# A change to a kernel

A Trainium2 kernel in Tile. Each change is traced through the code before it is run; then its result is given, and at the end why.

## The inputs

From the reference program:

~~~python
D_MODEL = 1024
BATCH = 1
SEQ = 512
DEPTH = 2
GRID_W = 64
CTX_LEN = 256
HEAD_DIM = 128
A_HEADS = 4
A_KV_HEADS = 2
B_HEADS = 4
B_KV_HEADS = 2
Q_WIDTH = (A_HEADS + B_HEADS) * HEAD_DIM
KV_WIDTH = 2 * (A_KV_HEADS + B_KV_HEADS) * HEAD_DIM
BLOCK = 128
WINDOW = 128
ROPE_THETA = 10000.0
FNET_GROUPS = 4
D_FF = 2816
CONV_W = 3
N_MOD = 6
N_ATTN_LAYERS = (DEPTH + 1) // 2
N_FOURIER_LAYERS = DEPTH // 2
EPS = 1e-6
kernel_name = "hybrid_dit_attn_fnet_convffn"
F32 = jnp.float32
_drawn_inputs = setup_inputs
def setup_inputs(seed: int = 0) -> dict:
    key = jax.random.key(seed)
    ks = jax.random.split(key, 17)
    def nrm(k, shape, scale):
        return jax.random.normal(k, shape, F32) * scale
    return {
        "x": nrm(ks[0], (BATCH, SEQ, D_MODEL), 1.0),
        "c": nrm(ks[1], (BATCH, D_MODEL), 1.0),
        "ctx": nrm(ks[2], (BATCH, CTX_LEN, D_MODEL), 1.0),
        "c_ctx": nrm(ks[3], (D_MODEL,), 1.0),
        "mod_w": nrm(ks[4], (DEPTH, D_MODEL, N_MOD * D_MODEL), 0.5 * D_MODEL ** -0.5),
        "mod_b": nrm(ks[5], (DEPTH, N_MOD * D_MODEL), 0.02),
        "norm_g": 1.0 + nrm(ks[6], (DEPTH, 4, D_MODEL), 0.02),
        "attn_w_in": nrm(ks[7], (N_ATTN_LAYERS, D_MODEL, Q_WIDTH + KV_WIDTH), D_MODEL ** -0.5),
        "attn_w_out": nrm(ks[8], (N_ATTN_LAYERS, Q_WIDTH, D_MODEL), Q_WIDTH ** -0.5),
        "q_norm_g": 1.0 + nrm(ks[9], (N_ATTN_LAYERS, HEAD_DIM), 0.02),
        "k_norm_g": 1.0 + nrm(ks[10], (N_ATTN_LAYERS, HEAD_DIM), 0.02),
        "sink": nrm(ks[11], (N_ATTN_LAYERS, B_HEADS), 0.5),
        "fourier_w_out": nrm(ks[12], (N_FOURIER_LAYERS, D_MODEL, D_MODEL), D_MODEL ** -0.5),
        "ffn_w_up": nrm(ks[13], (DEPTH, D_MODEL, 2 * D_FF), D_MODEL ** -0.5),
        "ffn_conv_w": nrm(ks[14], (DEPTH, CONV_W, 2 * D_FF), CONV_W ** -0.5),
        "ffn_conv_b": nrm(ks[15], (DEPTH, 2 * D_FF), 0.02),
        "ffn_w_down": nrm(ks[16], (DEPTH, D_FF, D_MODEL), D_FF ** -0.5),
    }
def setup_inputs(seed=0):
    import zlib
    import numpy as np
    out = dict(_drawn_inputs(seed))
    spreads = {}
    factors = {'norm_g': 3.229, 'q_norm_g': 8.0, 'k_norm_g': 8.0, 'sink': 64.0, 'ffn_conv_b': 5.395}
    for name, (base, spread) in spreads.items():
        noise = np.random.default_rng([zlib.crc32(name.encode()), seed]).standard_normal(out[name].shape)
        drawn = base * np.exp(spread * noise) if base else spread * noise
        out[name] = __import__('jax').numpy.asarray(drawn.astype(out[name].dtype))
    for name, factor in factors.items():
        out[name] = (out[name] * factor).astype(out[name].dtype)
    return out
~~~

## The kernel

This version passes the check below. Parts that the changes do not touch are left out, as marked.

~~~python
import math
from contextlib import ExitStack, contextmanager
import numpy as np
import concourse.bass as bass
import concourse.tile as tile
from concourse import mybir
from concourse._compat import with_exitstack
F32 = mybir.dt.float32
F32R = mybir.dt.float32r
BF16 = mybir.dt.bfloat16
I32 = mybir.dt.int32
AF = mybir.ActivationFunctionType
ALU = mybir.AluOpType
AX = mybir.AxisListType
PSUM = bass.MemoryType.PSUM
P = 128
D = 1024
KC = D // P
T = 512
TT = T // P
HT = T // 2
TC = 256
NK = TC + T
DFF = 2816
NF = DFF // P
GROUPS = [[(0, 8), (8, 6), (14, 8)], [(0, 4), (4, 6), (10, 6), (16, 6)]]
FIRST = 3
SUMS = [5, 7]
SEVEN = [(5, 6, 8, 10, 12, 14, 15, 17, 18, 20), (8, 9, 10, 11, 12, 13, 14, 15, 16, 17, 18, 19, 20, 21)]
GEMV = {0: (0, 5, 7), 1: (0, 2, 4, 6)}
DOWN = {8: 4, 9: 4, 10: 1, 11: 1, 12: 1, 13: 2, 14: 1, 15: 2, 16: 1, 17: 1, 18: 1, 19: 2, 20: 1, 21: 2}
NSKEW = [6, 5]
EPS = 1e-6
SCALE = P ** -0.5
NEG = -1e30
SK = 4
SW = 1
SWEEP = [3, 6]
GP = [1, 1]
BP = [4, 1]
SIDE = 16
STAT = 32
XW = 1088
CPAD, TPAD, ZPAD, UPAD = 32, 32, 32, 56
WPAD = 8
WARM = 36
HOT = [5, 5, 2]
HOT2 = [2, 2, 2]
START = ("M0 W0 R0 T0 B0 X0 W1 F00 X1 Q1 B1 M1 R1 T1 M2 F01 T2 F10 M3 F11 W2 T3 F20 Y2 M4 F21 T4 W3 F30 R2 F31 F02 F12 "
         "W4 F22 F32 M5 T5 W5 F40 F41 M6 T6 F42 W6 F50 F52 M7 T7 W7 F60 F62 F51 F61 F70 F71 F72")
FILL = [[1, 0, 1, 2, 1, 1, 1, 1],
# ... lines 52 to 58 left out
KEPT = 5
C_C, C_CC, C_MB, C_NG, C_CW, C_CB = 0, 8, 16, 112, 176, 440
C_SINK, C_ALL = 528, 532
K_ID, K_SEL, K_QD, K_ALL = 0, 128, 256, 260
@with_exitstack
def kernel_body(ctx: ExitStack, tc: tile.TileContext, a):
    nc = tc.nc
    V, S, G, PE, SY = nc.vector, nc.scalar, nc.gpsimd, nc.tensor, nc.sync
    cnt = [0]
    nbufs = {}
    def mk(pool, shape, dt=F32, tag=None, bufs=1):
        cnt[0] += 1
        n = nbufs.setdefault((id(pool), tag), (pool, bufs))[1]
        return pool.tile(shape, dt, tag=tag, name=f"{tag}_{cnt[0]}", bufs=n)
    @contextmanager
    def later(n):
        p = tc.cur_priority
        tc.cur_priority = p + n
        yield
        tc.cur_priority = p
    def f(ap):
        return ap.bitcast(F32)
    def mm3(out, ah, al, bh, bl, start, stop, skip=False):
        i = PE.matmul(out, lhsT=ah, rhs=bh, start=start, stop=False, skip_group_check=skip)
        PE.matmul(out, lhsT=ah, rhs=bl, start=False, stop=False, skip_group_check=skip)
        return i, PE.matmul(out, lhsT=al, rhs=bh, start=False, stop=stop, skip_group_check=skip)
    def follow(i, j):
        tc.add_manual_dep(i.ins, j.ins.name, mybir.DependencyInfo(
            mybir.DependencyClass.NoSync, mybir.DependencyReason.DATA), reason="order")
    fences = {}
    def fence():
        fences.clear()
        for i in nc.cur_bb.bb.instructions:
            fences[i.engine] = i.name
    def held(i):
        if i.ins.engine in fences:
            tc.add_manual_dep(i.ins, fences[i.ins.engine], mybir.DependencyInfo(
                mybir.DependencyClass.NoSync, mybir.DependencyReason.DATA), reason="fence")
    def split(h, l, src, eng=V):
        i = S.copy(out=h, in_=src), eng.tensor_tensor(out=l, in0=src, in1=f(h), op=ALU.subtract)
        for j in i:
            held(j)
    cp = ctx.enter_context(tc.tile_pool(name="cp", bufs=1))
    wp = ctx.enter_context(tc.tile_pool(name="wp", bufs=1))
    def raw(shape, src):
        t = mk(wp, shape, F32, "raw", 3)
        SY.dma_start(out=t, in_=src)
        return t
    def wpair(shape):
        if (id(wp), "wh") not in nbufs:
            mk(wp, [P, WPAD], F32, "wpad")
        return mk(wp, shape, F32R, "wh", 5), mk(wp, shape, F32R, "wl", 5)
    away = mk(ctx.enter_context(tc.tile_pool(name="dr", bufs=1, space=bass.MemoryType.DRAM)), [P, KC, T], F32, "away")
    cols = mk(cp, [P, C_ALL], F32, "cols")
    SY.dma_start(out=cols[:, :C_CW], in_=a["cols"][:, :C_CW])
    con = mk(cp, [P, K_ALL + 2], F32, "con")
    xT = mk(cp, [P, KC, T], F32, "xT")
    yT = mk(cp, [P, KC, T], F32, "yT")
    def two(tag):
        t = mk(cp, [P, KC * T + STAT], F32R, tag)
        return [t[:, o:o + KC * T].rearrange("p (k t) -> p k t", k=KC) for o in (0, STAT)]
    hh, hst = two("hh")
    ident = con[:, K_ID:K_ID + P]
    ones32 = mk(cp, [P, 32], F32, "ones32")
    hl, lst = two("hl")
    V.memset(ones32, 1.0)
    scol = cols[:, C_C:C_C + 16].rearrange("p (a b) -> p a b", a=2)
    eps = con[:, K_ALL:K_ALL + 1]
    once = con[:, K_ALL + 1:K_ALL + 2]
    V.memset(eps, EPS)
    mods = mk(cp, [P, 2, 6, KC], F32, "mods")
    der = mk(cp, [P, 2, 4, KC], F32, "der")
    def ng(l, i):
        return cols[:, C_NG + (l * 4 + i) * KC:C_NG + (l * 4 + i + 1) * KC]
    def newton(y, v, t):
        V.tensor_tensor(out=t, in0=y, in1=y, op=ALU.mult)
        V.scalar_tensor_tensor(out=t, in0=t, scalar=-0.5, in1=v, op0=ALU.mult, op1=ALU.mult)
        V.scalar_tensor_tensor(out=y, in0=t, scalar=1.5, in1=y, op0=ALU.add, op1=ALU.mult)
    def rsqrt(y, v, t):
        V.tensor_scalar(out=t.bitcast(I32), in0=v.bitcast(I32), scalar1=1, scalar2=None, op0=ALU.logical_shift_right)
        V.tensor_scalar(out=y.bitcast(I32), in0=t.bitcast(I32), scalar1=-1.0, scalar2=float(0x5F3759DF),
                        op0=ALU.mult, op1=ALU.add)
        for _ in range(3):
            newton(y, v, t)
    W4 = HT // 4
    def busy(ps, src, n):
        for _ in range(n):
            PE.matmul(ps[:32, :src.shape[1]], lhsT=ones32, rhs=src, start=True, stop=True)
    def stat_add(ps, sq, n, first, last):
        w = n // 4
        for j in range(4):
            PE.matmul(ps[32 * j:32 * j + 32, :w], lhsT=ones32, rhs=sq[:, j * w:(j + 1) * w], start=first, stop=last)
    def stat_x(ps, h, k):
        hs = halves[h]
        one = k > KC - 3
        if one or k % 2:
            sq = mk(cp, [P, T], F32, "sq", 2)
            n = 1 if one else 2
            S.activation(out=sq[:, :n * HT].rearrange("p (a b) -> p a b", a=n), in_=xT[:, k + 1 - n:k + 1, hs],
                         func=AF.Square)
            for i in range(n):
                with later(-10000 if i else 0):
                    stat_add(ps, sq[:, halves[i]], HT, i + 1 - n + k == 0, k == KC - 1)
    def rstd(ps):
        w = ps.shape[1]
        v, t, r = (mk(cp, [P, W4], F32, "st_" + c, n)[:, :w] for c, n in (("v", 2), ("t", 1), ("r", 1)))
        S.activation(out=r, in_=ps, func=AF.Abs_reciprocal_sqrt, bias=eps, scale=1.0 / D)
        V.tensor_scalar(out=v, in0=ps, scalar1=1.0 / D, scalar2=EPS, op0=ALU.mult, op1=ALU.add)
        V.tensor_tensor(out=t, in0=r, in1=r, op=ALU.mult)
        V.scalar_tensor_tensor(out=t, in0=t, scalar=-0.5, in1=v, op0=ALU.mult, op1=ALU.mult)
        V.scalar_tensor_tensor(out=v, in0=t, scalar=1.5, in1=r, op0=ALU.add, op1=ALU.mult)
        return v
    def stat_all(ps, sq, first, last):
        PE.matmul(ps[:, :HT], lhsT=ones32[:, :1].to_broadcast([P, P]), rhs=sq, start=first, stop=last)
    def rstd_all(ps):
        ps = ps[:, :HT]
        r, t, v = (mk(cp, [P, HT], F32, "md_t", 4) for _ in range(3))
        R = mk(cp, [P, HT], F32, "Rs", 3)
        S.activation(out=r, in_=ps, func=AF.Abs_reciprocal_sqrt, bias=eps, scale=1.0 / D)
        S.activation(out=v, in_=ps, func=AF.Identity, bias=eps, scale=1.0 / D)
        V.tensor_tensor(out=t, in0=r, in1=r, op=ALU.mult)
        V.scalar_tensor_tensor(out=t, in0=t, scalar=-0.5, in1=v, op0=ALU.mult, op1=ALU.mult)
        V.scalar_tensor_tensor(out=R, in0=t, scalar=1.5, in1=r, op0=ALU.add, op1=ALU.mult)
        return R
    def spread(r, pps, tag="misc"):
        Rs = mk(cp, [P, HT], F32, "Rs", 3)
        V.tensor_tensor(out=Rs.rearrange("p (j w) -> p j w", j=4), in0=r.unsqueeze(1).to_broadcast([P, 4, W4]),
                        in1=con[:, K_QD:K_QD + 4].unsqueeze(2).to_broadcast([P, 4, W4]), op=ALU.mult)
        R = mk(pps, [P, T], F32, tag, 2)
        PE.matmul(R[:, :HT], lhsT=con[:, K_SEL:K_SEL + P], rhs=Rs, start=True, stop=True)
        S.copy(out=Rs, in_=R[:, :HT])
        return Rs
    def stat_bcast(ps, pps, tag="misc"):
        return spread(rstd(ps[:, :W4]), pps, tag)
# ... lines 193 to 208 left out
    class YStat:
        def __init__(self, pool=None, direct=1, late=None):
            self.pool = pool
            self.late = late
            self.direct = direct
            self.acc = None
            self.n = [0, 0]
            self.ps = {}
            self.last = {0: [], 1: []}
        def add(self, pps, src, hs):
            sl = slice(hs[0] * HT, (hs[-1] + 1) * HT)
# ... lines 220 to 227 left out
            if self.late and hs == [1] and n >= KC - 3:
                sq = mk(self.late, [P, T], F32, "cv%d" % (n % 2), 2)
                S.activation(out=sq[:, sl], in_=src, func=AF.Square)
                self.last[1].append(sq)
                return
            if not (self.direct > 1 and n == KC - 1 and hs == [1]):
# ... lines 234 to 239 left out
            for h in hs:
                self.last[h].append(sq)
        def sums_all(self, pps, h):
            ps = mk(pps, [P, T], F32, "misc", 2)
            stat_all(ps, self.acc[:, halves[h]], True, False)
            stat_all(ps, self.last[h][0][:, halves[h]], False, True)
            return ps
        def sums(self, pps, h):
            for i, sqs in self.last.items():
                if sqs:
                    self.ps[i] = mk(pps, [P, T], F32, "misc", 2)
                    stat_add(self.ps[i], self.acc[:, halves[i]], HT, True, False)
                for sq in sqs:
                    stat_add(self.ps[i], sq[:, halves[i]], HT, False, sq is sqs[-1])
            self.last = {0: [], 1: []}
            return self.ps[h]
    def x_update(h, l, gi, R, k, eng=None):
        hs = halves[h]
        t = mk(cp, [P, HT], F32, "md_t", 4)
        m = V.scalar_tensor_tensor(out=t, in0=yT[:, k, hs], scalar=der[:, l, gi, k:k + 1], in1=R, op0=ALU.mult,
                               op1=ALU.mult)
        return m, (eng or (G if k % 2 else V)).tensor_tensor(out=xT[:, k, hs], in0=xT[:, k, hs], in1=t, op=ALU.add)
    def remod(h, am, bm, R, ks=range(KC), eng=None):
        hs = halves[h]
        mod_tiles([(hh[:, k, hs], hl[:, k, hs], xT[:, k, hs], am[:, k:k + 1], bm[:, k:k + 1]) for k in ks], R,
                  [yT[:, k, hs] for k in ks], eng)
    def boundary(ys, h, l, gi, pps, nxt=None, out=None):
        hs = halves[h]
        R = stat_bcast(ys.sums(pps, h), pps)
# ... lines 269 to 277 left out
        if nxt:
            R = stat_bcast(ps, pps)
# ... lines 280 to 282 left out
    class Plain:
        def __init__(self):
            self.acc = yT[:, 0, :]
            self.last = yT[:, KC - 1, :]
        def tiles(self, ys, h, l, gi, pps, am, urgent=False, eng=None, pe=False):
            hs = halves[h]
# ... lines 289 to 294 left out
            R = stat_bcast(ps, pps)
# ... lines 296 to 300 left out
            for k in range(KC):
                i = x_update(h, l, gi, R, k, eng)
                if urgent and k == 1:
                    follow(i[0], j)
                j = i[1]
                x = xT[:, k, hs]
# ... lines 307 to 311 left out
                else:
                    sq = mk(cp, [P, T], F32, "sq", 2)[:, :HT] if 0 < k < KC - 1 else (self.last if k else self.acc)[
                        :, hs]
                    S.activation(out=sq, in_=x, func=AF.Square)
# ... lines 316 to 319 left out
        def columns(self, h, pps):
            ps = mk(pps, [P, T], F32, "misc", 2)
            for i in range(2):
                t = 2 * h + i
                for n, s in enumerate((self.acc, self.last)):
                    PE.matmul(ps[:, 2 * i:2 * i + 2], lhsT=s[:, t * P:(t + 1) * P], rhs=ones32[:, :2], start=n == 0,
                              stop=n == 1)
            return rstd(ps[:, :4])
        def rows(self, h):
            return rstd(self.ps[:, h * W4:(h + 1) * W4])
    def derive(l, v):
        if v in (1, 4):
            V.scalar_tensor_tensor(out=der[:, l, v // 2, :], in0=mods[:, l, v, :], scalar=1.0, in1=ng(l, v // 2),
                                   op0=ALU.add, op1=ALU.mult)
        elif v in (2, 5):
            n = v // 2 + (v == 5)
            V.tensor_tensor(out=der[:, l, n, :], in0=mods[:, l, v, :], in1=ng(l, n), op=ALU.mult)
    def gemv_jobs(jobs, pps, away=None):
# ... lines 338 to 341 left out
        def load():
            if len(ws) < len(todo):
                l, v, kk = todo[len(ws)]
                src = a["mod_r"][6 * l + v - 2, kk]
                if not places:
                    ws.append(raw([P, 2, D], src))
                    return
                ws.append(places[len(ws) % 2])
                SY.dma_start(out=ws[-1], in_=src)
        if places:
# ... lines 352 to 377 left out
    def gemv_pair(l, v, pps, xp):
        w = [mk(xp.first, [P, D], F32, n, 4) for n in ("xh", "xl")]
        def load(kk):
            for i in range(2):
                SY.dma_start(out=w[i], in_=a["mod_r"][6 * l + v - 2, kk][:, i, :])
# ... lines 383 to 397 left out
    def gemv_end(l, v, acc, pps):
        ps = mk(pps, [P, T], F32, "misc", 2)
        for j in range(4):
            PE.matmul(ps[32 * j:32 * j + 32, :256], lhsT=ones32, rhs=acc[:, j * 256:(j + 1) * 256], start=True,
                      stop=True)
        rs = acc
        S.copy(out=rs[:, :256], in_=ps[:, :256])
        yield
        gemv_out(l, v, rs, pps)
    def gemv_out(l, v, rs, pps, tag="misc"):
        tp = mk(pps, [P, T], F32, tag, nbufs[id(pps), tag][1])
        for b in range(2):
            PE.transpose(out=tp[:, b * P:(b + 1) * P], in_=rs[:, b * P:(b + 1) * P], identity=ident)
        mo = C_MB + l * 48 + v * KC
        V.tensor_tensor(out=mods[:, l, v, :].rearrange("p (j b) -> p j b", b=2),
                        in0=tp[:, :256].rearrange("p (b j r) -> p j b r", b=2, r=32)[:, :, :, 0],
                        in1=cols[:, mo:mo + KC].rearrange("p (j b) -> p j b", b=2), op=ALU.add)
        derive(l, v)
    def gemv_early(jobs, places, accs, pps):
        ws = {}
        def load(n):
            if n < KC * len(jobs):
                (l, v), k = jobs[n // KC], n % KC
                ws[n] = places[n % len(places)]()
                SY.dma_start(out=ws[n], in_=a["mod_r"][6 * l + v - 2, k // 2][:, k % 2, :])
# ... lines 423 to 429 left out
        for n in range(KC * len(jobs)):
# ... lines 431 to 438 left out
            if k == KC - 1:
                ends.append(gemv_end(*jobs[n // KC], acc, pps))
            elif k in (1, 3):
                for e in ends:
# ... lines 443 to 447 left out
    def gemv_pe(pps):
        ps = mk(pps, [P, T], F32, "gm", 1)
        w = {}
        for k in range(KC):
            w[k] = raw([P, 2048], a["mod_p"][k])
            if k % 2:
                m = []
                for c in (k, k - 1):
                    for q in range(4):
                        with later(-10000 if m else 0):
                            m.append(PE.matmul(ps[32 * q:32 * q + 32, :], lhsT=spad[:, c, :],
                                               rhs=w[c][:, q * T:(q + 1) * T], start=c == 1, stop=c == KC - 2))
                        if c < k:
                            follow(m[-1], m[q])
            yield
        rs = mk(cp, [P, T], F32, "sq", 2)
# ... lines 464 to 467 left out
        V.tensor_tensor(out=mods[:, 0, 4:6, :].rearrange("p v k -> p (v k)").rearrange("p (j b) -> p j b", b=4),
                        in0=tp.rearrange("p (b j r) -> p j b r", b=4, r=32)[:, :, :, 0],
                        in1=cols[:, C_MB + 32:C_MB + 48].rearrange("p (j b) -> p j b", b=4), op=ALU.add)
# ... lines 471 to 473 left out
    def pump(it, n=1):
        for _ in range(n):
            next(it, None)
    def out_weights(u, xp):
        r = raw([P, KC, 256], a["w_out"][u])
        ws = []
        for i in range(2):
            wh, wl = (xp.weights if u >= 2 else wpair)([P, KC, P])
            split(wh, wl, r[:, :, i * P:(i + 1) * P])
            ws.append([(wh[:, k, :], wl[:, k, :]) for k in range(KC)])
        return ws
    with ExitStack() as es:
        ap = es.enter_context(tc.tile_pool(name="ap", bufs=1, reuse_waits="tile"))
        Q = yT.rearrange("p a b -> p (a b)").rearrange("p (t d) -> p t d", d=D)
        K = mk(ap, [P, 6, T], F32, "K")
# ... lines 489 to 498 left out
        def keys(kv, parts):
            b0 = 0
            for pt, n in parts:
                for b in range(n):
                    PE.transpose(out=pt[:, b * P:(b + 1) * P], in_=K[:, b0 + b, kv * P:(kv + 1) * P], identity=ident)
                split(kh[:, b0 * P:(b0 + n) * P], kl[:, b0 * P:(b0 + n) * P], pt[:, :n * P])
                b0 += n
        def values(kv):
            vh, vl = wpair([P, 6, P])
            split(vh, vl, Vv[:, :, kv * P:(kv + 1) * P])
            return vh, vl
        with ExitStack() as e1:
            pj = e1.enter_context(tc.tile_pool(name="pj", bufs=1, reuse_waits="tile"))
            pps = e1.enter_context(tc.tile_pool(name="pps", bufs=1, space=PSUM, reuse_waits="tile"))
# ... lines 513 to 517 left out
            def load_mod(c):
                if c == KC - 1:
                    for i in range(2):
                        SY.dma_start(out=tails[i], in_=a["mod_s"][c, :, 4 * i:4 * i + 4, :])
                    return
                if hold[c] is None:
                    hold[c] = raw([P, KC, 256], a["mod_s"][c])
                else:
                    SY.dma_start(out=hold[c], in_=a["mod_s"][c])
            kva = {}
            def load_kva(c):
                kva[c] = raw([P, 2, T], a["w_kva"][c])
            def load_x(o):
                for k in range(0, KC, 4):
                    SY.dma_start(out=xT[:, k:k + 4, halves[o]], in_=a["xT"][:, o, k:k + 4, :])
# ... lines 533 to 559 left out
            def mod_tile(c):
                w = [tails[k // 4][:, k % 4, :] if c == KC - 1 else hold[c][:, k, :] for k in range(KC)]
                ps = mk(pps, [P, T], F32, "misc", 2)
                for k in range(KC):
                    j = k % 4
                    PE.matmul(ps[32 * j:32 * j + 32, :256], lhsT=spad[:, k, :], rhs=w[k], start=k < 4,
                              stop=k >= 4)
                rs = mk(cp, [P, T], F32, "sq", 2)[:, :256]
                S.copy(out=rs, in_=ps[:, :256])
                mps[c] = ps, rs
            def mod_turn(c):
                ps, rs = mps.pop(c)
                for b in range(2):
                    PE.transpose(out=ps[:, (b + 2) * P:(b + 3) * P], in_=rs[:, b * P:(b + 1) * P], identity=ident)
                md = modc[:, c, :, :]
                V.reduce_sum(out=md, in_=ps[:, 256:].rearrange("p (b j r) -> p b r j", b=2, r=32)[:, :, 0:2, :],
                             axis=AX.X)
                V.tensor_tensor(out=md, in0=md, in1=cols[:, C_MB:C_MB + 16].rearrange("p (v k) -> p k v", v=2)[
                    :, c, :].unsqueeze(2).to_broadcast([P, 2, 2]), op=ALU.add)
                V.tensor_scalar(out=derc[:, c, :], in0=md[:, 1, :], scalar1=1.0, scalar2=ng(0, 0)[:, c:c + 1],
                                op0=ALU.add, op1=ALU.mult)
            sqx = mk(pj, [P, 6, HT], F32, "sqx")
            nsq = [0]
            def x_sums(src, n, eng=V, hot=0, ps=None, ks=range(KC)):
                if ps is None:
                    ps = mk(pps, [P, T], F32, "mm", 6)
                for k in ks:
                    sq = sqx[:, nsq[0] % 6, :]
                    nsq[0] += 1
                    if k % 2:
                        eng.tensor_tensor(out=sq[:, :n], in0=src[:, k, :], in1=src[:, k, :], op=ALU.mult)
                    else:
                        i = S.activation(out=sq[:, :n], in_=src[:, k, :], func=AF.Square)
                        if nsq[0] == 1:
                            follow(i, ahead)
                    stat_add(ps, sq, n, k == 0, k == KC - 1)
                busy(warm, sq[:, :n], hot)
# ... lines 597 to 630 left out
            def weights(c):
                if c % 2 == 0:
                    kw[c // 2] = wpair([P, 2, T])
                wh, wl = kw[c // 2]
                split(wh[:, c % 2, :], wl[:, c % 2, :], kva[c // 2][:, c % 2, :])
            ps0 = x_sums(xT[:, :, halves[0]], HT, V, HOT[0])
            def sums(i):
                ks = range(4 * i, 4 * i + 4)
                Rs[1] = x_sums(xT[:, :, halves[1]], HT, ps=Rs.get(1), ks=ks)
            def bcast(i, ps):
                Rs[i] = stat_bcast(ps, pps)
# ... lines 642 to 658 left out
            for s in START.split():
# ... lines 660 to 662 left out
                if pe:
                    if done is not None:
                        tc.add_manual_dep(pe[0], done, mybir.DependencyInfo(
                            mybir.DependencyClass.NoSync, mybir.DependencyReason.DATA), reason="order")
                    done = pe[-1].name
            S.activation(out=once, in_=modc[:, KC - 1, 0, 0:1], func=AF.Exp, scale=0.0)
            SY.dma_start(out=rope, in_=a["rope"])
            gqk = mk(cp, [P, HT], F32, "Rs", 3)
            SY.dma_start(out=gqk, in_=a["gqk"])
            mask = mk(cp, [P, HT], F32, "md_t", 4).rearrange("p (a b) -> p a b", a=2)
            SY.dma_start(out=mask, in_=a["mask"])
            V.tensor_copy(out=maskb, in_=mask)
            yf = yT.rearrange("p a b -> p (a b)").rearrange("p (n d) -> p n d", d=D)
            ce = []
            def context_place(i):
                if not ce:
                    ce.append(mk(pj, [P, KC, TC], F32, "cT").rearrange("p a b -> p (a b)").rearrange(
                        "p (n d) -> p n d", d=D))
                return ce[0][:, i, :]
            gate = gemv_early([(0, 2), (0, 3)], [lambda i=i: yf[:, i, :] for i in range(3)] + [
                lambda i=i: context_place(i) for i in range(2)],
                [yf[:, 3, :], sqx[:, 0:4, :].rearrange("p a b -> p (a b)")], pps)
            pump(gate)
            V.tensor_copy(out=identb, in_=ident)
            def roped(dst, src, t0, gcol, stats=None, last=G, first=False):
                n = src.shape[1]
                eng = V if gcol is None else last
                if stats is not None:
                    sq = mk(cp, [P, T], F32, "sq", 2)[:, :n * 256]
                    S.activation(out=sq.rearrange("p (t c) -> p t c", c=256), in_=src, func=AF.Square)
                if gcol is not None:
                    g = mk(cp, [P, T], F32, "sq", 2).rearrange("p (t c) -> p t c", t=2)[:, :n, :]
                    V.tensor_tensor(out=g.rearrange("p t (h d) -> p (t h) d", d=P),
                                    in0=src.rearrange("p t (h d) -> p (t h) d", d=P),
                                    in1=gqk[:, gcol:gcol + P].unsqueeze(1).to_broadcast([P, 2 * n, P]), op=ALU.mult)
                    src = g
                if stats is not None and not first:
                    V.reduce_sum(out=stats, in_=sq.rearrange("p (a d) -> p a d", d=P), axis=AX.X)
                t2 = mk(cp, [P, T], F32, "sq", 2).rearrange("p (t c) -> p t c", t=2)[:, :n, :]
                sv = src.rearrange("p t (h s d) -> p t h s d", s=2, d=64)
                tv = t2.rearrange("p t (h s d) -> p t h s d", s=2, d=64)
                for s in range(2):
                    eng.tensor_tensor(out=tv[:, :, :, s, :], in0=sv[:, :, :, 1 - s, :],
                                    in1=rope[:, 1, t0:t0 + n, s * 64:(s + 1) * 64].unsqueeze(2).to_broadcast(
                                        [P, n, 2, 64]), op=ALU.mult)
                d4 = dst.rearrange("p t (h d) -> p t h d", d=P)
                V.tensor_tensor(out=d4, in0=src.rearrange("p t (h d) -> p t h d", d=P),
                                in1=rope[:, 0, t0:t0 + n, :].unsqueeze(2).to_broadcast([P, n, 2, P]), op=ALU.mult)
                last.tensor_tensor(out=dst, in0=dst, in1=t2, op=ALU.add)
                if first:
                    V.reduce_sum(out=stats, in_=sq.rearrange("p (a d) -> p a d", d=P), axis=AX.X)
            kst = mk(pj, [P, 6, 2], F32, "kst")
            krs = mk(pj, [P, 12], F32, "krs")
            ktm = mk(pj, [P, 12], F32, "ktm")
            def k_out(dst, src, t0, is_ctx):
                if is_ctx:
                    S.copy(out=dst, in_=src)
                else:
                    roped(dst, src, t0, None)
            for ps, (sh, sl, t, b) in zip(acc, tiles):
                S.copy(out=Vv[:, b, 0:256], in_=ps[:, 256:512])
                src = ps[:, 0:256].unsqueeze(1)
                dst = K[:, b:b + 1, 0:256]
                if sh is ch:
                    sq = mk(cp, [P, T], F32, "sq", 2)[:, :256]
                    S.activation(out=sq, in_=src[:, 0, :], func=AF.Square)
                    V.tensor_tensor(out=dst.rearrange("p t (h d) -> p (t h) d", d=P),
                                    in0=src.rearrange("p t (h d) -> p (t h) d", d=P),
                                    in1=gqk[:, P:2 * P].unsqueeze(1).to_broadcast([P, 2, P]), op=ALU.mult)
                    V.reduce_sum(out=kst[:, b, :], in_=sq.rearrange("p (a d) -> p a d", d=P), axis=AX.X)
                else:
                    roped(dst, src, t, P, kst[:, b, :])
            kv = kst.rearrange("p a b -> p (a b)")
            V.tensor_scalar(out=kv, in0=kv, scalar1=1.0 / P, scalar2=EPS, op0=ALU.mult, op1=ALU.add)
            rsqrt(krs, kv, ktm)
            for b in range(6):
                for h in range(2):
                    sl_ = K[:, b, h * P:(h + 1) * P]
                    G.tensor_scalar(out=sl_, in0=sl_, scalar1=krs[:, 2 * b + h:2 * b + h + 1], scalar2=0.0,
                                    op0=ALU.mult, op1=ALU.add)
            def group_weights(g):
                r = raw([P, KC, 256], a["w_in"][g])
                out = []
                for i in range(2):
                    wh, wl = wpair([P, 4, 256])
                    split(wh, wl, r[:, 4 * i:4 * i + 4, :])
                    out.append((wh, wl))
                return out
            def project(ps, ws, sh, sl, t0):
                for i in range(2):
                    tk = slice((t0 + i) * P, (t0 + i + 1) * P)
                    for k in range(KC):
                        wh, wl = ws[k // 4]
                        mm3(ps[:, i, :], sh[:, k, tk], sl[:, k, tk], wh[:, k % 4, :], wl[:, k % 4, :], k == 0,
                            k == KC - 1)
                        if k % 2:
                            yield
            def q_out(qi, t0, ps):
                dst = Q[:, t0:t0 + 2, qi * 256:(qi + 1) * 256]
                if qi < 2:
                    first = qi == 0 and t0 == 2
                    with later(-10000 if first else 0):
                        roped(dst, ps, t0, 0, qst[:, qi, t0:t0 + 2, :].rearrange("p a b -> p (a b)"), V, first)
                else:
                    roped(dst, ps, t0, None)
                if qi < 2 and t0:
                    q, r = (v[:, qi, :, :].rearrange("p t h -> p (t h)") for v in (qst, qrs))
                    V.tensor_scalar(out=q, in0=q, scalar1=1.0 / P, scalar2=EPS, op0=ALU.mult, op1=ALU.add)
                    rsqrt(r, q, qtm)
                    V.tensor_scalar(out=qsc[:, 2 * qi:2 * qi + 2, :].rearrange("p h t -> p t h"),
                                    in0=qrs[:, qi, :, :], scalar1=SCALE, scalar2=None, op0=ALU.mult)
            blocks = [(hst, lst, 0, 2), (hst, lst, 2, 4), (ch, cl, 0, 0)]
            for g, kind in enumerate(["kb", "vb", "qa"]):
                ws = group_weights(g)
                if g == 2:
                    v_kv = []
                if g == 2:
                    w_q = group_weights(3)
                for sh, sl, t0, kb in (blocks if kind[0] != "q" else blocks[:2]):
# ... lines 782 to 790 left out
                    else:
                        if t0 == 0:
                            keys(0, [(mk(pps, [P, T], F32, "misc", 2), n) for n in (2, 4)])
                        else:
                            v_kv.append(values(0))
                        q_out(0, t0, ps)
            def queries(pps, ws):
                for qi in range(1, 4):
                    ws = ws or group_weights(qi + 2)
                    for t0 in (0, 2):
                        ps = mk(pps, [P, 2, 256], F32, "gm", 1)
                        yield from project(ps, ws, hst, lst, t0)
                        q_out(qi, t0, ps)
                    ws = None
        with ExitStack() as e2:
            at = e2.enter_context(tc.tile_pool(name="at", bufs=1, reuse_waits="tile"))
            aps = e2.enter_context(tc.tile_pool(name="aps", bufs=1, space=PSUM, reuse_waits="tile"))
# ... lines 808 to 824 left out
            def kept(head):
                return Q[:, :, head * P:(head + 1) * P], [v[:, head, :].rearrange("p (t d) -> p t d", d=P)
                                                          for v in (hh, hl)]
            def pv(head, Ps, vh, vl):
# ... lines 829 to 831 left out
                def turn(kt):
# ... lines 833 to 845 left out
                    tl[kt] = mk(at, [P, T], F32R, "tl", 2)
                    split(th[kt][:, c], tl[kt][:, c], pt[:, c])
                turn(0)
                turn(1)
# ... lines 850 to 859 left out
                else:
                    split(hh[:, head, :], hl[:, head, :], po)
                yield
            V.tensor_scalar(out=nsink, in0=cols[:, C_SINK:C_SINK + 4], scalar1=-1.0, scalar2=None, op0=ALU.mult)
            pend = iter(())
            def queries_t(head):
                qh = mk(at, [P, T], F32R, "qh", 1)
                ql = mk(at, [P, T], F32R, "ql", 1)
                pt = mk(aps, [P, T], F32, "PT", 2)
                for j in range(TT):
                    PE.transpose(out=pt[:, j * P:(j + 1) * P], in_=Q[:, j, head * P:(head + 1) * P],
                                 identity=ident)
                with later(-10000):
                    split(qh, ql, pt)
                return qh, ql
            qh, ql = queries_t(0)
            pump(rest, 12)
            for head in range(8):
# ... lines 878 to 883 left out
                for j in range(TT):
# ... lines 885 to 894 left out
                    else:
# ... lines 896 to 907 left out
                        reg, n = ps[:, 256:512 + nl], TC + nl
                    V.reduce_max(out=mx[:, 0:1], in_=reg, axis=AX.X)
                    if is_a:
                        sc = qsc[:, head, j:j + 1]
# ... lines 912 to 924 left out
                    G.tensor_scalar(out=pr[:, :n], in0=pr[:, :n], scalar1=mx[:, 4:5], scalar2=0.0,
                                    op0=ALU.mult, op1=ALU.add)
                    Ps.append(pr)
                    if j == 3 and head < 7:
                        if head % 2:
# ... lines 930 to 933 left out
                    if head % 2 and j == 1:
                        v_kv.append(values(kv + 1) if kv < 3 else None)
                    for i in range(2):
                        pump(pend)
                        pump(rest if head < 6 else gem0, FILL[head][2 * j + i])
                    i = 4 * (head - 6) + j
                    if 0 <= i < KEPT:
                        src, (dh, dl) = kept(i)
                        split(dh, dl, src, G)
                if head == 5:
                    pump(rest, 1000)
# ... lines 945 to 959 left out
    fx = ctx.enter_context(tc.tile_pool(name="fx", bufs=1, reuse_waits="tile"))
    pps = ctx.enter_context(tc.tile_pool(name="fps", bufs=1, space=PSUM, reuse_waits="tile"))
    n0 = (der[:, 0, 2, :], mods[:, 0, 3, :])
    n1 = (der[:, 1, 0, :], mods[:, 1, 0, :])
    n2 = (der[:, 1, 2, :], mods[:, 1, 3, :])
    def y_mm(pps, wts, movs, hs, last=True, ps=None):
        n = len(wts) - 1
        if ps is None:
            ps = mk(pps, [P, T], F32, "mm", 6)
            first = 0
        else:
            first = n
        sl = slice(hs[0] * HT, (hs[-1] + 1) * HT)
        m = []
        for h in hs:
            s = halves[h]
            for i in range(first, n + last):
                (wh, wl), (bh, bl) = wts[i], movs[i]
                m.append(mm3(ps[:, s], wh, wl, bh[:, s], bl[:, s], i == 0 and h == hs[0], i == n, len(hs) > 1))
        if first == 0 and len(hs) > 1:
            follow(m[len(m) // 2][0], m[0][0])
        return ps, sl
    def beside(pool, shape, tag):
        n, m = shape[1:]
        return mk(pool, [P, XW], F32R, tag, 4)[:, SIDE:SIDE + n * m].rearrange("p (a b) -> p a b", b=m)
    class Pairs:
        def __init__(self, es):
            self.first = es.enter_context(tc.tile_pool(name="x0", bufs=1, reuse_waits="tile"))
        def rest(self, es):
            self.pool = es.enter_context(tc.tile_pool(name="xp", bufs=1, reuse_waits="tile"))
            return self
        def pair(self, shape):
            return mk(self.first, shape, F32R, "xh", 4), mk(self.first, shape, F32R, "xl", 4)
        def spare(self, shape):
            return mk(self.pool, shape, F32R, "zh", 4), mk(self.pool, shape, F32R, "zl", 4)
        def weights(self, shape):
            return [beside(self.first, shape, n) for n in ("xh", "xl")]
        def spare_weights(self, shape):
            n, m = shape[1:]
            o = SIDE if n * m + SIDE <= 1024 else 0
            return [mk(self.pool, [P, 1024], F32R, t, 4)[:, o:o + n * m].rearrange("p (a b) -> p a b", b=m)
                    for t in ("zh", "zl")]
    def up_weights(l, pairs, fis, eng=V):
        for fi in fis:
            r = raw([P, 2, KC, P], a["w_up"][l, fi])
            for i in range(2):
                wh, wl = pairs([P, KC, P])
                split(wh, wl, r[:, i, :, :], eng)
                yield [(wh[:, k, :], wl[:, k, :]) for k in range(KC)]
    def up_weights_dma(l, pairs, fis):
        ws = [(pairs([P, KC, P]), a["w_up"][l, fi][:, i]) for fi in fis for i in range(2)]
        for (wh, wl), src in ws:
            G.dma_start(out=wh, in_=src)
        yield
        for i, ((wh, wl), src) in enumerate(ws):
            if i:
                G.dma_start(out=ws[i - 1][0][1], in_=ws[i - 1][1], accum_op=ALU.add)
            last = [j.name for j in nc.cur_bb.bb.instructions if j.engine == mybir.EngineType.Activation][-1]
            j = S.activation(out=wl, in_=f(wh), func=AF.Copy, scale=-1.0)
            tc.add_manual_dep(j.ins, last, mybir.DependencyInfo(
# ... lines 1020 to 1023 left out
    KH = KC // 2
    def blocks_of(v):
        return [[v[:, c * KH:(c + 1) * KH, h] for h in halves] for c in range(2)]
    def seven_inputs(xp):
# ... lines 1028 to 1035 left out
        for n, src in (("5", b11), ("6", b22), ("4", b21), ("7", b12)):
            b[n] = xp.spare([P, KH, HT])
            split(*b[n], src)
        return b
    def seven_weights(l, fi):
# ... lines 1041 to 1049 left out
        for names, src in (("1", a4[:, 0:1]), ("57", s[:, 0:2]), ("63", s[:, 2:4]), ("24", a4[:, 1::2])):
            wh, wl = wpair([P, len(names), KH, P])
            split(wh, wl, src)
            for i, n in enumerate(names):
                w[n] = wh[:, i], wl[:, i]
        return w
    def seven_products(l, fi, pps, bs):
# ... lines 1057 to 1060 left out
        def product(n, ps, h):
            (wh, wl), (bh, bl) = w[n], bs[n]
            new = id(ps) not in begun
            m = []
            for k in range(KH):
                m += mm3(ps[:, halves[h]], wh[:, k, :], wl[:, k, :], bh[:, k, :], bl[:, k, :], new and k == 0,
                         k == KH - 1, True)
            if new:
                begun[id(ps)] = m[-1]
            else:
                follow(m[0], begun[id(ps)])
        product("1", y, 1)
        S.copy(out=xs[:, :HT], in_=y[:, HT:])
# ... lines 1074 to 1080 left out
        V.tensor_tensor(out=x, in0=x, in1=xs, op=ALU.add)
        product("7", y, 1)
        S.copy(out=ys[:, :HT], in_=y[:, HT:])
        V.tensor_tensor(out=y, in0=y, in1=ys, op=ALU.add)
        return x, y
    def out_proj(xp, ys, ws):
        O = [(hh[:, k, :], hl[:, k, :]) for k in range(KC)]
        def part(d, hs):
            ps, sl = y_mm(pps, ws[d], O, hs)
            S.copy(out=yT[:, d, sl], in_=ps[:, sl])
            ys.add(pps, yT[:, d, sl], hs)
# ... lines 1092 to 1107 left out
    def ffn(l, xp, ready, pre, mid, gem, plain=None):
# ... lines 1109 to 1111 left out
        H = [(hh[:, k, :], hl[:, k, :]) for k in range(KC)]
        def up_mm(ps, w, sl):
            return [mm3(ps[:, sl], wh, wl, bh[:, sl], bl[:, sl], k == 0, k == KC - 1)
                    for k, ((wh, wl), (bh, bl)) in enumerate(zip(w, H))]
# ... lines 1116 to 1137 left out
        def gated(fi, cg, cv, f0):
            S.activation(out=cg, in_=cg, func=AF.Silu)
            V.tensor_tensor(out=cv, in0=cg, in1=cv, op=ALU.mult)
            if (fi - f0) % 2 == 0:
                gs["t"] = places.pop(0) if l and (f0 == 0 or f0 == 10 and fi < 14) else xp.pair([P, 2, T])
            gh, gl = (t[:, (fi - f0) % 2, :] for t in gs["t"])
            split(gh, gl, cv)
            gs[fi] = (gh, gl)
        def down_part(gi, w, g_, d, hs, ps=None, end=False):
            ps, sl = y_mm(pps, w, g_, hs, True, ps)
            if gi == 0:
                S.copy(out=yT[:, d, sl], in_=ps[:, sl])
            else:
                V.tensor_tensor(out=yT[:, d, sl], in0=yT[:, d, sl], in1=ps[:, sl], op=ALU.add)
            if end:
                ys.add(pps, yT[:, d, sl], hs)
        def down_weights(gi, nch, d, pairs):
            r = raw([P, nch, P], a["w_down%d%d" % (l, gi)][d])
            wh, wl = pairs([P, nch, P])
            split(wh, wl, r)
            return [(wh[:, c, :], wl[:, c, :]) for c in range(nch)]
        def down_tiles(gi, nch, g_):
            yield
            for d in range(KC):
                down_part(gi, down_weights(gi, nch, d, wpair), g_, d, [0, 1])
                pump(gem, d in GEMV.get(gi, ()))
                yield
        first = []
        def begin(us):
            for u in us:
                fi, i = divmod(u, 2)
                if u >= len(ready):
                    ready.extend(up_weights(l, xp.weights if u >= 4 and l == 0 else wpair, [fi]))
                first.append((fi, i, ready[u], mk(pps, [P, T], F32, "mm", 6) if plain is None or u < skew else None))
        def sweep(us, sl, ks=range(KC)):
            for k in ks:
                bh, bl = H[k]
                for u in us:
                    w, ps = first[u][2:]
                    mm3(ps[:, sl], w[k][0], w[k][1], bh[:, sl], bl[:, sl], k == 0, k == KC - 1)
# ... lines 1178 to 1184 left out
        else:
# ... lines 1186 to 1205 left out
            R = [plain.rows(0), None]
# ... lines 1207 to 1233 left out
        ncw = mk(cp, [P, 3, NF], F32, "ncw")
        V.tensor_scalar(out=ncw, in0=cols[:, C_CW + l * 132:C_CW + (l + 1) * 132].rearrange("p (t f) -> p t f", t=3)[
            :, :, NF:], scalar1=-1.0, scalar2=None, op0=ALU.mult)
# ... lines 1237 to 1266 left out
            def part(d, hs, ps=None):
                down_part(gi, ws[d], g_, d, hs, ps, end)
            def weights(d):
                ws[d] = down_weights(gi, nch, d, xp.spare_weights if end and 4 <= d < 7 else wpair)
# ... lines 1271 to 1293 left out
    def fourier_early(n):
        r = mk(wp, [P, n, 4, 2, P], F32, "raw", 3)
        for d in range(n):
            SY.dma_start(out=r[:, d], in_=a["w_f"][d])
        for d in range(n):
            wh, wl = wpair([P, 2, 4, P])
            for i, op in enumerate((ALU.add, ALU.subtract)):
                pm = mk(pps, [P, T], F32, "mm", 6).rearrange("p (g c) -> p g c", g=4)
                V.tensor_tensor(out=pm, in0=r[:, d, :, i, :], in1=r[:, d, :, 1 - i, :], op=op)
                split(wh[:, i], wl[:, i], pm)
            w_f.append((wh, wl))
    w_f = []
    def between(y):
        fourier_early(2)
        pump(plain.tiles(y, 0, 0, 3, pps, n1[0], False, V), 6)
# ... lines 1309 to 1315 left out
    with ExitStack() as es:
        up = es.enter_context(tc.tile_pool(name="up", bufs=1, reuse_waits="tile", side="right"))
        M1 = 258
        B = [mk(up, [P, 4, 256], F32R, "B%d" % i) for i in range(2)]
        A = [mk(up, [P, 4, 320], F32R, "A%d" % i)[:, :, :M1] for i in range(2)]
        N = [mk(up, [4, 320], F32R, "N%d" % i)[:, :M1] for i in range(2)]
        mk(up, [P, UPAD], F32, "upad")
        wk = es.enter_context(tc.tile_pool(name="wk", bufs=1, reuse_waits="tile", side="right"))
        zs = ExitStack()
        zp = zs.enter_context(tc.tile_pool(name="zp", bufs=1, reuse_waits="tile"))
# ... lines 1326 to 1328 left out
        Z = [mk(zp, [P, TT, 4, 256], F32R, "Z%d" % i) for i in range(2)]
# ... lines 1330 to 1353 left out
        def tables(h, r=None):
            if h == 0:
                for (th, tl), src in ((ct, lc), (st, ls)):
                    split(th[:, 0:2, :], tl[:, 0:2, :], src[:, 0:2, :], G)
                return
            for i in range(2):
                t = 2 * h + i
                rc = r[:, 2 * i:2 * i + 1]
                for (th, tl), src in ((ct, lc), (st, ls)):
                    S.activation(out=th[:, t, :], in_=src[:, t, :], func=AF.Copy, scale=rc)
                    V.scalar_tensor_tensor(out=tl[:, t, :], in0=src[:, t, :], scalar=rc, in1=f(th[:, t, :]),
                                           op0=ALU.mult, op1=ALU.subtract)
# ... lines 1366 to 1379 left out
        sums, ends = {}, {}
        def over_tokens(key, i, lhs, tab, ts, last=True):
            n = tab[0].shape[2]
            m = lhs[0].shape[2]
# ... lines 1384 to 1393 left out
            return ps
        def cosines(key, dst, lhs, ts, b):
            ps = over_tokens(key, 0, lhs, ct, ts)
            if ts[-1] == TT - 1:
                V.tensor_tensor(out=ps[:, 0:1], in0=ps[:, 0:1], in1=b, op=ALU.add)
                split(dst[0], dst[1], ps)
        def group(g, ts):
            cosines(g, [v[:, g, :] for v in A], [z[:, :, g, 0:P] for z in Z], ts, fb[:, g:g + 1])
            ps = over_tokens((g // 2,), g % 2, [z[:, :, g, P:] for z in Z], st, ts, g % 2 == 1)
            if ts[-1] == TT - 1 and g % 2:
                split(B[0][:, g - 1:g + 1, :], B[1][:, g - 1:g + 1, :],
                      sums[g // 2,].rearrange("p (a b) -> p a b", a=2))
        def fourier_weights(d):
            r = raw([P, 4, 2, P], a["w_f"][d])
            pm = (yT[:, 6:8, :] if d in (3, 5) else mk(cp, [P, 2, T], F32, "gacc")).rearrange(
                "p a (g c) -> p a g c", g=4)
            held(V.tensor_tensor(out=pm[:, 0, :, :], in0=r[:, :, 0, :], in1=r[:, :, 1, :], op=ALU.add))
            held(V.tensor_tensor(out=pm[:, 1, :, :], in0=r[:, :, 1, :], in1=r[:, :, 0, :], op=ALU.subtract))
            wh, wl = wpair([P, 2, 4, P])
            split(wh, wl, pm)
            return wh, wl
# ... lines 1415 to 1475 left out
    with ExitStack() as es:
# ... lines 1477 to 1487 left out
        R = rstd_all(ys.sums_all(pps, 1))
# ... lines 1489 to 1522 left out
    def colv(v):
        return np.asarray(v).reshape(-1, P).T
# ... lines 1525 to 1529 left out
    def chan(v):
        return v.T.reshape(KC, P, -1).transpose(1, 0, 2)
    w_in = i["attn_w_in"][0]
    hp = np.concatenate([perm, P + perm])
    def rows(cidx):
        return w_in[:, cidx].reshape(KC, P, -1)
# ... lines 1536 to 1557 left out
def kernel(**inputs):
# ... lines 1559 to 1564 left out
    for n, v in arrays.items():
        a[n[3:]] = nc.dram_tensor(n, v.shape, mybir.dt.from_np(v.dtype), kind="ExternalInput").ap()
    a["out"] = nc.dram_tensor("out_xT", (P, KC, T), F32, kind="ExternalOutput").ap()
# ... lines 1568 to 1573 left out
~~~

## The check

Each version is built for the chip and then run in the instruction-level simulator with its race detector on. The run must end, and the outputs must be finite and agree with the reference within bounds. A version can fail by a data race, a semaphore race, a deadlock, NaN or inf, wrong values, a read of memory that it has not written, or a refusal by the build. The simulator fills memory that was never written with NaN and refuses most reads of bytes that still belong to an earlier tile. Tile gives a tile its slot at its first write; tiles of one tag take their slots in the order in which the code first writes them, while other ready work may be reordered; a deadlock over slots is found when the kernel is built. The race detector takes semaphore waits and drains, with what follows from them, as order. Queue order serves between TensorE's matmuls and transposes, except in the row-tile case below; on another engine it does not order a compute instruction's write after an earlier compute instruction's read, whatever the distance. It also counts as data races, when nothing orders them, two engines on one PSUM bank and 32-partition quadrant, reads included; two matmuls from different row tiles of one tiling mode into one bank and quadrant; and two Pool instructions in which different Q7 cores both read or both write the same 16 partitions, the cores being counted from each operand's start partition. A wait on an engine's compute instruction covers its earlier compute instructions. Most reads of SBUF or PSUM bytes last written under another tensor's name are refused, padding included.

## Change 1, to the kernel above

~~~diff
--- before.py
+++ after.py
@@ -98,6 +98,7 @@
         i = S.copy(out=h, in_=src), eng.tensor_tensor(out=l, in0=src, in1=f(h), op=ALU.subtract)
         for j in i:
             held(j)
+        return i
     cp = ctx.enter_context(tc.tile_pool(name="cp", bufs=1))
     wp = ctx.enter_context(tc.tile_pool(name="wp", bufs=1))
     def raw(shape, src):
@@ -708,9 +709,11 @@
                 d4 = dst.rearrange("p t (h d) -> p t h d", d=P)
                 V.tensor_tensor(out=d4, in0=src.rearrange("p t (h d) -> p t h d", d=P),
                                 in1=rope[:, 0, t0:t0 + n, :].unsqueeze(2).to_broadcast([P, n, 2, P]), op=ALU.mult)
-                last.tensor_tensor(out=dst, in0=dst, in1=t2, op=ALU.add)
+                end = last.tensor_tensor(out=dst, in0=dst, in1=t2, op=ALU.add)
                 if first:
-                    V.reduce_sum(out=stats, in_=sq.rearrange("p (a d) -> p a d", d=P), axis=AX.X)
+                    follow(V.reduce_sum(out=stats, in_=sq.rearrange("p (a d) -> p a d", d=P), axis=AX.X), end)
+                    behind.append(end)
+            behind = []
             kst = mk(pj, [P, 6, 2], F32, "kst")
             krs = mk(pj, [P, 12], F32, "krs")
             ktm = mk(pj, [P, 12], F32, "ktm")
@@ -745,7 +748,9 @@
                 out = []
                 for i in range(2):
                     wh, wl = wpair([P, 4, 256])
-                    split(wh, wl, r[:, 4 * i:4 * i + 4, :])
+                    j = split(wh, wl, r[:, 4 * i:4 * i + 4, :])[1]
+                    if behind:
+                        follow(j, behind[0])
                     out.append((wh, wl))
                 return out
             def project(ps, ws, sh, sl, t0):
~~~

### Trace

1. Hunks in order.
 - `split` now returns its pair `(S.copy, tensor_tensor)`. No buffer changes.
 - `roped` names its last add `end`. When `first` is true, the `V.reduce_sum` of `sq` into `stats` gets a NoSync edge behind `end`, and `end` is appended to `behind`. The tiles in play are those of tag "sq" in pool `cp`, 2 slots, [P, 512] F32 each.
 - `behind = []` is bound after `def roped`, in the same scope.
 - `group_weights` takes element 1 of the pair, the subtract that writes `wl` (tag "wl", 5 slots), and places it behind `behind[0]` if there is one.

2. The return value of `split`. `i` is a tuple of two instructions and the loop over `held(j)` stays. Other callers drop the result. In `group_weights`, `[1]` is `eng.tensor_tensor` with the default `eng=V`, a Vector instruction. No new operand exists. This closes at `return i`.

3. Direction of the edge. `follow(i, j)` calls `tc.add_manual_dep(i.ins, j.ins.name, ...)`, so the first argument goes after the second. The use in `seven_products` agrees: `follow(m[0], begun[id(ps)])` puts a later product behind the earlier one. In `roped` this means `reduce_sum` after `end`.

4. When is `first` true? `q_out` has `first = qi == 0 and t0 == 2`. The "qa" pass runs `blocks[:2]`, whose t0 values are 0 and 2, and ends each trip with `q_out(0, t0, ps)`. Trip t0=0: `first` is False, the reduce stands ahead of `t2`, and no edge is added. Trip t0=2: `roped(dst, ps, 2, 0, qst[...], V, True)`. So `gcol` is 0 (not None), `stats` is given, and `last` and `eng` are both V. Later calls with qi of 1 to 3 have `first` False. The edge is made exactly once.

5. Does the `behind` edge make a cycle? Calls for g = 0, 1, 2 and `w_q = group_weights(3)` come before `q_out(0, 2, ps)`, so `behind` is empty for them. Only `group_weights(4)` and `group_weights(5)` inside `queries` see it. Their subtracts are written after `end`, on the same engine, and `end` needs nothing from those weights. Taken alone this edge points from later code to earlier code and closes no loop.

6. Does the first edge leave tag "sq" able to turn over? For t0=2, n is 2, and the tiles are written in this order:
 - `sq`: `mk(cp, [P, T], F32, "sq", 2)`, written by `S.activation(... func=AF.Square)`.
 - `g`: the same tag, since `gcol is not None`, written by the V multiply with `gqk`; then `src = g`.
 - `t2`: the same tag again, first written by `eng.tensor_tensor(out=tv[...], in0=sv[...])`, where `sv` is a view of `src`, that is of `g`.
 Three tiles of this call use two slots. `sq` and `g` hold both when `t2` wants its first write, whatever older tiles have released.

7. Which of the two can be released before `t2` is written? `g` is read by both `t2` multiplies through `sv[:, :, :, 1 - s, :]`, and by the multiply into `d4`. Its last access therefore cannot precede the first write of `t2`. That leaves `sq`. Its accessors are the Square and `V.reduce_sum(out=stats, in_=sq...)`. For t0=2 the reduce stands after `end` in the code. Before the change it needed only `sq` and `stats`, so it was ready work that could be scheduled ahead of the first `t2` write, and that released the slot.

8. With the new edge the chain is:
 - the first write of `t2` needs the slot of `sq`;
 - the slot of `sq` needs `reduce_sum` done;
 - `reduce_sum` is held behind `end`;
 - `end` is `last.tensor_tensor(out=dst, in0=dst, in1=t2, ...)`, which reads `t2` and must follow both writes of it.
 The chain returns to its start.

9. Can a third slot break the loop? `mk` fixes the count by `nbufs.setdefault((id(pool), tag), (pool, bufs))[1]`, and the printed "sq" tiles of `cp` all give 2. The slices `[:, :n * 256]` and the `rearrange` views are still whole tiles of the tag. The priority from `later(-10000)` changes preference among ready work and cannot make the `t2` write ready. Being NoSync does not help either, because the edge still binds the order in which the instructions are placed.

10. Remaining places: the closure on `behind` is bound before any call with `first` true, and the earlier K calls pass the default False and never touch the name. `end` is a Vector instruction in that call, so both ends of each edge sit on one engine. Data values and access patterns are untouched.

11. Weighing: the weight-split edges are harmless. The edge on `reduce_sum` closes a cycle through the two "sq" slots on every schedule, and the scheduler should meet it while building, before any simulation. The forecast is a slot deadlock at the `q_out(0, 2, ...)` call.

Verdict before the run: it deadlocks (chance of passing: 3 in 100).

### Result

The version deadlocked.

~~~text
DeadlockException: Deadlock detected!
Tile ncw_1261_9560 (needed by I-9561, InstTensorScalarPtr from kernel.py::1240) is waiting for a slot of tag 'ncw' of pool 'cp' (bufs=1); all of that tag's slots are held by ncw_625_4113.
Tile raw_421_2673 (needed by I-2674, InstDMACopy from kernel.py::106) is waiting for a slot of tag 'raw' of pool 'wp' (bufs=3); all of that tag's slots are held by raw_196_1577, raw_293_2043, raw_411_2630.
Tile sq_175_1367 (needed by I-1368, InstTensorTensor from kernel.py::706) is waiting for a slot of tag 'sq' of pool 'cp' (bufs=2); all of that tag's slots are held by sq_173_1363, sq_174_1365.
Tile wh_225_1701 (needed by I-1703, InstTensorCopy from kernel.py::98) is waiting for a slot of tag 'wh' of pool 'wp' (bufs=5); all of that tag's slots are held by wh_158_1221, wh_160_1225, wh_171_1359, wh_197_1579, wh_199_1583.
Tile gm_184_1464 (needed by I-1465, InstMatmult from kernel.py::82) is waiting for a slot of tag 'gm' of pool 'aps' (bufs=1); all of that tag's slots are held by gm_180_1405.
If the tiles on a line above must be live at the same time, raise bufs= for their tag or give some of them another tag.
  line 1573, in kernel: with tile.TileContext(nc) as tc:
~~~

## Trying a fix

Step 8 found it: sq_175_1367 is t2, first written by I-1368 at line 706; holders sq_173_1363 and sq_174_1365 are sq and g. The reduction must precede t2, so its edge behind end goes, while behind keeps the weight splits after end.

~~~diff
--- before.py
+++ after.py
@@ -712,5 +712,5 @@
                 end = last.tensor_tensor(out=dst, in0=dst, in1=t2, op=ALU.add)
                 if first:
-                    follow(V.reduce_sum(out=stats, in_=sq.rearrange("p (a d) -> p a d", d=P), axis=AX.X), end)
+                    V.reduce_sum(out=stats, in_=sq.rearrange("p (a d) -> p a d", d=P), axis=AX.X)
                     behind.append(end)
             behind = []
~~~

The reduction again needs only its own operands, so it can release sq before t2 wants a slot, as in the version that passes. The edges left bind later weight subtracts behind end, which needs none of those weights. No tile or space is added. The remaining risk is that the changed order of the splits meets a slot or fence in left-out lines, which is small. Chance of passing: 90 in 100.

The patched version passed the check.

The run confirms that the build passes without the reduce edge; the patched version was not run on a chip. The patch cures the fault for the check and gives up one part of the change, the order of `reduce_sum` behind `end`. The try's "keeps the weight splits after end" is too wide: `[1]` selects the subtract, and `S.copy` gets no such edge.

## Why change 1 failed

The rule that decides the case comes from the check's description: a tile takes its slot at its first write, and a deadlock over slots is found when the kernel is built. A NoSync edge counts here because it binds the placing of instructions. Before the change, the reduce was written last in this call but was free to run ahead of the first write of `t2`; that freedom protected these lines.

On a chip. The build stops while the instructions are being ordered, so no program exists and nothing reaches a chip.

The trace in hindsight. Step 8 decided it, and steps 6 and 7 hold: three tiles stand against two slots, and `g` cannot be the one released. Step 5's clearing of the `behind` edge also holds: the patched version keeps that edge and passes. Two claims went beyond the printed lines without affecting the verdict: step 2's "Other callers drop the result" and step 5's statement that only groups 4 and 5 see `behind`, since the call of `queries` is not printed.

To carry over. When a NoSync edge delays the last reader of a rotating tile, take each later tile of its tag that must be written before the edge's source, because it feeds that source or comes in the tag's order before a tile that does, and count the tiles of the tag that must be live at its first write, the delayed tile and the new one included. If that count exceeds the slots, the edge closes a cycle.
